# A change to a kernel

A Trainium2 kernel in Tile for eight cores. Each change is traced through the code before it is run; then its result is given, and at the end why.

## The inputs

From the reference program:

~~~python
D_MODEL = 2048
BATCH = 1
SEQ = 512
DEPTH = 1
BLK = 128
WINDOW = 128
HA = 16
KV_A = 2
G_A = HA // KV_A
DH_A = 64
HB = 8
DH_B = 64
N_BUCKETS = 32
MAX_DISTANCE = 128
H_BIAS = HA + HB
MEM_LEN = 256
HC = 4
DH_C = 128
D_FF = ((8 * D_MODEL // 3 + 255) // 256) * 256
QA_W = HA * DH_A
KVA_W = KV_A * DH_A
QB_W = HB * 2 * DH_B
VB_W = HB * 2 * DH_B
SPLITS = [QA_W, KVA_W, KVA_W, QB_W, QB_W, VB_W, D_MODEL, D_MODEL]
IN_WIDTH = sum(SPLITS)
SPLIT_IDX = [int(v) for v in np.cumsum(SPLITS)[:-1]]
LN_EPS = 1e-5
kernel_name = "hybrid_swa_sink_diffattn_deepnorm_layer"
_first_inputs = setup_float32
~~~

The reference program's inputs, by name, type and shape, before any split over the cores:

~~~text
x: bfloat16 [1, 512, 2048]
mem: bfloat16 [1, 256, 2048]
rel_bias_table: bfloat16 [32, 24]
w_in: bfloat16 [1, 2048, 8448]
sinks: bfloat16 [1, 16]
lambda_q1: bfloat16 [1, 64]
lambda_k1: bfloat16 [1, 64]
lambda_q2: bfloat16 [1, 64]
lambda_k2: bfloat16 [1, 64]
subln_w: bfloat16 [1, 128]
w_branch_a: bfloat16 [1, 1024, 2048]
w_branch_b: bfloat16 [1, 1024, 2048]
w_o: bfloat16 [1, 2048, 2048]
ln1_g: bfloat16 [1, 2048]
ln1_b: bfloat16 [1, 2048]
w_cq: bfloat16 [1, 2048, 512]
w_mem_kv: bfloat16 [1, 2048, 1024]
w_co: bfloat16 [1, 512, 2048]
ln2_g: bfloat16 [1, 2048]
ln2_b: bfloat16 [1, 2048]
w_gate_up: bfloat16 [1, 2048, 11264]
w_down: bfloat16 [1, 5632, 2048]
ln3_g: bfloat16 [1, 2048]
ln3_b: bfloat16 [1, 2048]
~~~

## The kernel

This version passes the check below.

~~~python
import math
import numpy as np
import ml_dtypes
import concourse.bass as bass
from concourse import mybir
from concourse.bass import AP
BF = mybir.dt.bfloat16
F32 = mybir.dt.float32
I32 = mybir.dt.int32
ACT = mybir.ActivationFunctionType
ALU = mybir.AluOpType
AX = mybir.AxisListType
G8 = [list(range(8))]
D = 2048
EPS = 1e-5
ALPHA = 2.0 ** 0.25
NEG = -1.0e30
FMAX = 3.4028234e38
def input_shard_spec():
    return {}
def _bias_onehots():
    x = np.arange(640)
    dist = 511 - x
    n = np.maximum(dist, 0)
    logv = np.log(np.maximum(n, 1).astype(np.float32) / np.float32(16)) / np.float32(math.log(128 / 16))
    large = np.minimum(16 + (logv * np.float32(16)).astype(np.int32), 31)
    bucket = np.where(n < 16, n, large)
    oh = np.zeros((33, 2, 640), np.float32)
    for i in range(640):
        if 0 <= dist[i] < 128:
            oh[bucket[i], 0, i] = 1.0
        else:
            oh[32, 0, i] = NEG
        if dist[i] >= 0:
            oh[bucket[i], 1, i] = 1.0
        else:
            oh[32, 1, i] = NEG
    return oh.astype(ml_dtypes.bfloat16)
def kernel(tc, ins, outs):
    nc = tc.nc
    x = ins["x"][0]
    mem = ins["mem"][0]
    w_in = ins["w_in"][0]
    wba_d, wbb_d, wo_d = ins["w_branch_a"][0], ins["w_branch_b"][0], ins["w_o"][0]
    wcq_d, wmkv_d, wco_d = ins["w_cq"][0], ins["w_mem_kv"][0], ins["w_co"][0]
    wgu_d, wdn_d = ins["w_gate_up"][0], ins["w_down"][0]
    out = outs[0][0]
    table = ins["rel_bias_table"]
    cst = np.concatenate([np.eye(128), np.eye(128)[::-1]], axis=1)
    cst_c = nc.inline_tensor(cst.astype(ml_dtypes.bfloat16), name="cstc")
    oh_c = nc.inline_tensor(_bias_onehots().reshape(33, 1280), name="ohc")
    gscr = nc.dram_tensor("gscr", [3, 1280], BF)
    sp, aq = nc.sync, nc.scalar
    pid = sp.partition_id()
    pidv = nc.vector.partition_id()
    import contextlib
    es = contextlib.ExitStack()
    with es:
        W = es.enter_context(tc.sbuf_pool(name="W", bufs=1))
        P2 = es.enter_context(tc.sbuf_pool(name="P2", bufs=2))
        S4 = es.enter_context(tc.sbuf_pool(name="S4", bufs=3))
        psM = es.enter_context(tc.psum_pool(name="psM", bufs=2))
        psA = es.enter_context(tc.psum_pool(name="psA", bufs=2))
        psB = es.enter_context(tc.psum_pool(name="psB", bufs=2))
        psC = es.enter_context(tc.psum_pool(name="psC", bufs=2))
        def wt(name, shape, dt=BF):
            return W.tile(shape, dt, name=name)
        bank = {id(psM): "m_ps", id(psA): "a_ps", id(psB): "b_ps", id(psC): "c_ps"}
        def ps(pool, shape, dt=F32):
            return pool.tile(shape, dt, name=bank[id(pool)])
        RA = wt("RA", [128, 15680])
        RB = wt("RB", [128, 16384])
        R1 = wt("R1", [128, 12288])
        wgt = wt("wg", [128, 11264])
        v4 = lambda r, o: r[:, o:o + 4096].rearrange("p (r a t) -> p r a t", r=8, a=2)
        x_all = [v4(RB, 0), v4(RB, 4096)]
        memT = RA[:, 0:4096].rearrange("p (r k t) -> p r k t", r=8, k=16)
        o_all = [v4(RA, 4160), v4(RB, 8192)]
        mix_all = [v4(RA, 8256), v4(RB, 12288)]
        cq_pay = [r[:, 4160:5184] for r in (RA, RB)]
        cq_all = [r[:, 5184:6208].rearrange("p (r t) -> p r t", r=8) for r in (RA, RB)]
        h2_all = [v4(RA, 0), v4(RB, 0)]
        hid_all = [r[:, 4160:14400].rearrange("p (j r t) -> p j r t", j=5, r=8) for r in (RA, RB)]
        hid5_all = [r[:, 14400:15424].rearrange("p (g t) -> p g t", g=4) for r in (RA, RB)]
        y3_all = [r[:, 0:4096].rearrange("p (b r t) -> p b r t", b=2, r=8) for r in (RA, RB)]
        kv_all = RA[:, 12352:14400].rearrange("p (r t) -> p r t", r=8)
        oc_all = [wt(f"oc_all{h}", [128, 8, 128]) for h in range(2)]
        st_all = [wt(f"st_all{i}", [128, 8, 4], F32) for i in range(4)]
        s3_all = [wt(f"s3_all{i}", [128, 8, 2], F32) for i in range(4)]
        xo = wt("xo", [128, 4, 256])
        xsrc = x[:, bass.ds(pid * 256, 256)].rearrange("(b p) c -> p b c", p=128)
        idfl = wt("idfl", [128, 256])
        ident, flip = idfl[:, 0:128], idfl[:, 128:256]
        oh = wgt[0:33, 1536:2816].rearrange("p (a b) -> p a b", a=2)
        tbl = wt("tbl", [33, 3])
        lt = wt("lt", [64, 4])
        skb = wt("skb", [128, 2])
        subw = wt("subw", [128, 1])
        ms = wgt[:, 1024:1536]
        kvw = wgt[:, 6656:10752].rearrange("p (k c) -> p k c", k=16)
        wka = R1[:, 0:1024].rearrange("p (k c) -> p k c", k=16)
        wv = R1[:, 3072:6144].rearrange("p (k c) -> p k c", k=16)
        grows = wt("grows", [8, 128])
        grow = wt("grow", [128, 6, 256])
        nc.vector.memset(tbl[32:33, :], 1.0)
        onesf = wt("onesf", [64, 128], F32)
        nc.vector.memset(onesf[:], 1.0)
        epsd = wt("epsd", [128, 2], F32)
        nc.vector.memset(epsd[:, 0:1], 4.0 * EPS * D * D)
        nc.vector.memset(epsd[:, 1:2], EPS * D * D)
        mhalf = wt("mhalf", [128, 2], F32)
        nc.vector.memset(mhalf[:], -0.5)
        QA, KA, VA, QB, KB, VB, GA, GB = 0, 1024, 1152, 1280, 2304, 3328, 4352, 6400
        outs_shared = [RA[:], RB[:], oc_all[0][:], oc_all[1][:]] + [s[:] for s in st_all + s3_all]
        cc = es.enter_context(tc.collective(replica_groups=G8, shared_outs=outs_shared, sems=40))
        es.enter_context(tc.manual_schedule())
        wqa, wqb, wkb, wmkv = (R1[:, o:o + 2048].rearrange("p (k c) -> p k c", k=16) for o in (1024, 6144, 8192, 10240))
        wga, wgb, wo = (wt(n, [128, 16, 256])[:] for n in ("wga", "wgb", "wo"))
        wba, wbb = (wt(n, [128, 8, 256])[:] for n in ("wba", "wbb"))
        wcq = wt("wcq", [128, 2, 512])
        wco = wt("wco", [128, 4, 256])
        free = {"PE": 0.0, "DVE": 0.0, "ACT": 1500.0, "Pool": 1000.0, "DMA": 700.0}
        ev = {}
        last_pe = []
        sem_i = [0]
        class Stage:
            def __init__(self, gen, ready=0.0):
                self.gen, self.ready, self.need, self.last = gen, ready, None, None
        cur = [Stage(None)]
        def account(name, dur, serial=True):
            st = cur[0]
            t = free[name]
            if st.last != name:
                t = max(t, st.ready + 100)
            elif serial:
                t = max(t, st.ready)
            free[name] = t + dur
            st.ready = max(st.ready, t + dur + (70 if name == "PE" else 0))
            st.last = name
        def width(ap):
            n = 1
            for d in ap.shape[1:]:
                n *= d
            return n
        class Engine:
            def __init__(self, engine, name, base, per, acc=0):
                self.engine, self.name, self.base, self.per, self.acc = engine, name, base, per, acc
            def __getattr__(self, op):
                real = getattr(self.engine, op)
                def call(*args, **kw):
                    inst = real(*args, **kw)
                    out = kw.get("out", args[0] if args else None)
                    n = width(kw["rhs"]) if op == "matmul" else width(out)
                    dur = self.base + self.per * n + (self.acc if "accum_out" in kw else 0)
                    account(self.name, dur, self.name != "PE")
                    if self.name == "PE":
                        last_pe[:] = [inst]
                    return inst
                return call
        pe = Engine(nc.tensor, "PE", 0, 0.512)
        ve = Engine(nc.vector, "DVE", 130, 0.8)
        sc = Engine(nc.scalar, "ACT", 80, 0.85, 90)
        gp = Engine(nc.gpsimd, "Pool", 150, 1.3)
        def use_dma(ns, lead):
            free["DMA"] = max(free["DMA"], max(cur[0].ready, lead)) + ns
            return free["DMA"]
        def spread(dst, src, pat, rearrange=False, **sizes):
            s = cc.sems[sem_i[0]]
            sem_i[0] += 1
            how = {"rearrange" if rearrange else "repeat": pat}
            inc = cc.remote_dma_broadcast_einops(dst, src, remote_sem=s, sizes=sizes or None, **how)
            cc.wait_inc(s, inc, acquire=[dst])
            st = cur[0]
            t = max(free["Pool"], st.ready) + 50
            free["Pool"] = t
            n = dst.shape[0] * width(dst) * (4 if dst.dtype == F32 else 2)
            st.ready = use_dma(n / 360, t + 400) + 400
            st.last = "DMA"
        def fire(name, at=None):
            ev[name] = cur[0].ready if at is None else at
        def run(stages):
            live = [Stage(g) for g in stages]
            while live or tails:
                live[0:0] = [Stage(g, cur[0].ready) for g in tails]
                tails.clear()
                best = soon = None
                for e in live:
                    if e.need is not None:
                        if e.need not in ev:
                            continue
                        e.ready = max(e.ready, ev[e.need])
                        e.need = None
                    if e.ready <= free["PE"] + AHEAD:
                        best = e
                        break
                    if soon is None or e.ready < soon.ready:
                        soon = e
                if best is None:
                    assert soon is not None, [e.need for e in live]
                    free["PE"] = soon.ready
                    best = soon
                cur[0] = best
                try:
                    kind, val = next(best.gen)
                except StopIteration:
                    live.remove(best)
                    continue
                if kind == "wait":
                    best.ready += val
                    best.last = None
                elif kind == "until":
                    best.ready = max(best.ready, val)
                elif kind == "need":
                    best.need = val
        AHEAD = 50
        STEP = ("step", 0)
        WAIT = lambda ns: ("wait", ns)
        NEED = lambda name: ("need", name)
        def rsqrt(v, shape):
            r = S4.tile(shape, F32, name="rs", bufs=4)
            gp.tensor_tensor(out=r[:], in0=v[:], in1=mhalf[:, 0:shape[1]], op=ALU.pow)
            return r
        def x_gather(h):
            yield NEED("xo" if h == 0 else "wga")
            px = ps(psC, [128, 2, 256], BF)
            for tb in range(2):
                for cb in range(2):
                    pe.transpose(px[:, cb, tb * 128:tb * 128 + 128], xo[:, 2 * h + tb, cb * 128:cb * 128 + 128], ident)
            xp = wgt[:, 5120 + h * 512:5632 + h * 512].rearrange("p (k t) -> p k t", k=2)
            (ve.tensor_copy if h == 0 else sc.copy)(xp, px[:])
            spread(x_all[h], xp, "R p a t -> S p R a t")
            fire(f"x{h}")
        mp = wgt[:, 6144:6656].rearrange("p (g j r) -> p g j r", g=4, j=4)
        def mem_gather():
            yield NEED("x1")
            yield NEED("ms")
            pm = ps(psC, [128, 4, 32, 4], BF)
            for j in range(4):
                pe.transpose(pm[:, j, :, :], ms[:, j * 128:(j + 1) * 128], ident)
            ve.tensor_copy(mp.rearrange("p g j r -> p j r g"), pm[:])
            spread(memT, mp.rearrange("p g j r -> p (g j) r"), "R p k t -> S p R k t")
            fire("mem")
        prod = wt("prod", [64, 2], F32)
        le = wt("le", [128, 2], F32)
        lam = wt("lam", [128, 1], F32)
        lab = wt("lab", [128, 1], F32)
        lamc = wt("lamc", [128, 2], F32)
        epss = wt("epss", [128, 1], F32)
        lim = wt("lim", [128, 1], F32)
        nsk = wt("nsk", [128, 2], F32)
        subs = wt("subs", [128, 1], F32)
        def lambdas():
            yield NEED("lt")
            ve.tensor_tensor(out=prod[:], in0=lt[:, 0:2], in1=lt[:, 2:4], op=ALU.mult)
            pl = ps(psC, [128, 2])
            pe.matmul(pl[:], lhsT=onesf[:], rhs=prod[:], start=True, stop=True)
            ve.tensor_scalar(le[:], pl[:], 88.0, None, op0=ALU.min)
            sc.activation(le[:], le[:], ACT.Exp)
            yield STEP
            ve.scalar_tensor_tensor(lam[:], le[:, 0:1], 0.2, le[:, 1:2], op0=ALU.add, op1=ALU.subtract)
            ve.scalar_tensor_tensor(lab[:], lam[:], -1.0, lam[:], op0=ALU.mult, op1=ALU.max)
            ve.tensor_scalar(lab[:], lab[:], 1.0, None, op0=ALU.max)
            ve.reciprocal(lamc[:, 0:1], lab[:])
            ve.scalar_tensor_tensor(lamc[:, 1:2], lam[:], -1.0, lamc[:, 0:1], op0=ALU.mult, op1=ALU.mult)
            ve.tensor_scalar(epss[:], lamc[:, 0:1], lamc[:, 0:1], EPS, op0=ALU.mult, op1=ALU.mult)
            ve.tensor_scalar(epss[:], epss[:], 1e-36, None, op0=ALU.max)
            ve.tensor_scalar(lim[:], lamc[:, 0:1], FMAX, lamc[:, 0:1], op0=ALU.mult, op1=ALU.mult)
            yield NEED("skb")
            ve.tensor_scalar(nsk[:], skb[:], -1.0, None, op0=ALU.mult)
            ve.tensor_scalar(subs[:], subw[:], 0.8, None, op0=ALU.mult)
            fire("lam")
        bias = wt("bias", [128, 1024])
        def biases():
            yield NEED("tbl")
            gsb = wgt[0:3, 2816:4096]
            ohf = oh.rearrange("p a b -> p (a b)")
            for c0, cn in ((0, 512), (512, 512), (1024, 256)):
                pg = ps(psC, [3, 512])
                pe.matmul(pg[:, 0:cn], lhsT=tbl[:], rhs=ohf[:, c0:c0 + cn], start=True, stop=True)
                ve.tensor_copy(gsb[:, c0:c0 + cn], pg[:, 0:cn])
            aq.dma_start(out=gscr[:, :], in_=gsb)
            tf = wgt[:, 4096:5120]
            aq.dma_start(out=tf[:, 0:512].rearrange("p (h j) -> p h j", h=2), in_=AP(gscr, 256, [[1, 128], [1280, 2], [1, 256]]))
            aq.dma_start(out=tf[:, 512:1024], in_=AP(gscr, 2560 + 640, [[1, 128], [1, 512]]))
            yield WAIT(6500)
            for i in range(2):
                pb = ps(psC, [128, 512])
                pe.matmul(pb[:], lhsT=flip, rhs=tf[:, i * 512:(i + 1) * 512], start=True, stop=True)
                sc.copy(bias[:, i * 512:(i + 1) * 512], pb[:])
            yield STEP
            fire("bias")
        qk = wt("qk", [128, 4, 512])
        qaT, kaT, qbT, kbT = (qk[:, i, :] for i in range(4))
        vsb = wt("vsb", [128, 4, 192])
        tg = wt("tg", [128, 2, 2, 512])
        def mm16(pool, w, src, m=128):
            p = ps(pool, [128, 256])
            for k in range(16):
                pe.matmul(p[0:m, :], lhsT=w(k), rhs=src[:, k // 2, k % 2, :], start=(k == 0), stop=(k == 15))
                if k % 4 == 3 and k < 15:
                    yield STEP
            return p
        def kv_weights():
            yield NEED("kvw")
            g = pidv // 4
            ve.tensor_copy(wka, kvw[:, :, bass.ds(g * 64, 64)])
            ve.tensor_copy(wv[:, :, 0:64], kvw[:, :, bass.ds(g * 64 + 128, 64)])
            fire("wkv")
        def proj_qkv(h):
            hs = slice(h * 256, h * 256 + 256)
            xa = x_all[h]
            yield NEED(f"x{h}")
            yield NEED("wqb")
            p = yield from mm16(psM, lambda k: wqb[:, k, :], xa)
            ve.tensor_scalar(qbT[:, hs], p[:], 0.125, None, op0=ALU.mult)
            yield NEED("wkb")
            p = yield from mm16(psM, lambda k: wkb[:, k, :], xa)
            sc.copy(kbT[:, hs], p[:])
            fire(f"qkb{h}")
            yield NEED("wkv")
            p = yield from mm16(psM, lambda k: wka[:, k, :], xa, 64)
            ve.tensor_copy(kaT[0:64, hs], p[0:64, :])
            sc.copy(kaT[64:128, hs], p[0:64, :])
            yield NEED("wqa")
            p = yield from mm16(psM, lambda k: wqa[:, k, :], xa)
            ve.tensor_scalar(qaT[:, hs], p[:], 0.125, None, op0=ALU.mult)
            fire(f"qka{h}")
            yield NEED("wv")
            for tb in range(2):
                p = ps(psM, [128, 192])
                for k in range(16):
                    pe.matmul(p[:], lhsT=xa[:, k // 2, k % 2, tb * 128:tb * 128 + 128], rhs=wv[:, k, :], start=(k == 0), stop=(k == 15))
                    if k % 4 == 3 and k < 15:
                        yield STEP
                sc.copy(vsb[:, 2 * h + tb, :], p[:])
                if tb == 0:
                    yield STEP
            fire(f"v{h}")
        def proj_gates(h):
            hs = slice(h * 256, h * 256 + 256)
            yield NEED(f"v{h}")
            for a, w in ((0, wga), (1, wgb)):
                yield NEED(("wga", "wgb")[a])
                for cb in range(2):
                    p = yield from mm16(psM, lambda k: w[:, k, cb * 128:cb * 128 + 128], x_all[h])
                    sc.activation(tg[:, a, cb, hs], p[:], ACT.Tanh, scale=0.5)
            fire(f"gates{h}")
        opay = [wt(f"opay{h}", [128, 2, 256]) for h in range(2)]
        def attn_a(h):
            yield NEED("bias")
            yield NEED("lam")
            yield NEED(f"qka{h}")
            if h:
                yield NEED("att_a")
            for n in (2 * h, 2 * h + 1):
                tb = n % 2
                qs = slice(n * 128, n * 128 + 128)
                lo = 0 if n > 0 else 128
                s = [ps(psA, [128, 256]) for _ in range(2)]
                mx = S4.tile([128, 2], F32, name="mx")
                for i in range(2):
                    pe.matmul(s[i][:, lo:], lhsT=qaT[i * 64:i * 64 + 64, qs], rhs=kaT[i * 64:i * 64 + 64, n * 128 - 128 + lo:n * 128 + 128], start=True, stop=True)
                for i in range(2):
                    ve.tensor_tensor_reduce(out=s[i][:, lo:], in0=s[i][:, lo:], in1=bias[:, i * 256 + lo:i * 256 + 256], scale=1.0, scalar=NEG, op0=ALU.add, op1=ALU.max, accum_out=mx[:, i:i + 1])
                nm = S4.tile([128, 2], F32, name="nm")
                ve.scalar_tensor_tensor(nm[:], mx[:], -1.0, nsk[:], op0=ALU.mult, op1=ALU.min)
                p = P2.tile([128, 2, 256], BF, name="p_a")
                sm = S4.tile([128, 4], F32, name="sm")
                ve.tensor_tensor(out=sm[:, 2:4], in0=nm[:], in1=nsk[:], op=ALU.subtract)
                yield STEP
                for i in range(2):
                    sc.activation(p[:, i, lo:], s[i][:, lo:], ACT.Exp, bias=nm[:, i:i + 1], accum_out=sm[:, i:i + 1])
                sc.activation(sm[:, 2:4], sm[:, 2:4], ACT.Exp)
                yield STEP
                dn = S4.tile([128, 2], F32, name="dn")
                ve.tensor_tensor(out=dn[:], in0=sm[:, 0:2], in1=sm[:, 2:4], op=ALU.add)
                ve.reciprocal(dn[:], dn[:])
                for i in range(2):
                    ve.tensor_scalar(p[:, i, lo:], p[:, i, lo:], dn[:, i:i + 1], None, op0=ALU.mult)
                yield STEP
                kbs = range(lo // 128, 2)
                pt = ps(psA, [128, 2, 2, 128], BF)
                for i in range(2):
                    for kb in kbs:
                        pe.transpose(pt[:, i, kb, :], p[:, i, kb * 128:kb * 128 + 128], ident)
                ptb = P2.tile([128, 2, 2, 128], BF, name="pt_a")
                sc.copy(ptb[:, :, lo // 128:, :], pt[:, :, lo // 128:, :])
                yield STEP
                yield NEED(f"v{h}")
                o = ps(psA, [128, 128])
                for i in range(2):
                    for j, kb in enumerate(kbs):
                        pe.matmul(o[i * 64:i * 64 + 64, :], lhsT=vsb[:, n - 1 + kb, 0:64], rhs=ptb[:, i, kb, :], start=(j == 0), stop=(kb == 1))
                ve.tensor_copy(opay[h][:, 0, tb * 128:tb * 128 + 128], o[:])
                yield STEP
            fire("att_a")
            spread(o_all[h][:, :, 0, :], opay[h][:, 0, :], "R p t -> S p R t")
            fire(f"oa{h}")
        def attn_b(h):
            yield NEED("bias")
            yield NEED("lam")
            yield NEED(f"qkb{h}")
            if h:
                yield NEED("att_b")
            for n in (2 * h, 2 * h + 1):
                tb = n % 2
                qs = slice(n * 128, n * 128 + 128)
                L = n * 128 + 128
                mx = S4.tile([128, 2], F32, name="mxb")
                ss = []
                for c in range(2):
                    s = ps(psB, [128, 512])
                    pe.matmul(s[:, 0:L], lhsT=qbT[c * 64:c * 64 + 64, qs], rhs=kbT[c * 64:c * 64 + 64, 0:L], start=True, stop=True)
                    ve.tensor_tensor_reduce(out=s[:, 0:L], in0=s[:, 0:L], in1=bias[:, 1024 - L:1024], scale=1.0, scalar=NEG, op0=ALU.add, op1=ALU.max, accum_out=mx[:, c:c + 1])
                    ss.append(s)
                nm = S4.tile([128, 2], F32, name="nmb")
                ve.tensor_scalar(nm[:], mx[:], -1.0, None, op0=ALU.mult)
                yield STEP
                p = P2.tile([128, 2, 512], BF, name="p_b")
                sm = S4.tile([128, 2], F32, name="smb")
                for c in range(2):
                    sc.activation(p[:, c, 0:L], ss[c][:, 0:L], ACT.Exp, bias=nm[:, c:c + 1], accum_out=sm[:, c:c + 1])
                yield STEP
                ve.reciprocal(sm[:], sm[:])
                ve.tensor_tensor(out=sm[:], in0=sm[:], in1=lamc[:], op=ALU.mult)
                a = P2.tile([128, 512], BF, name="a_b")
                ve.tensor_scalar(p[:, 1, 0:L], p[:, 1, 0:L], sm[:, 1:2], None, op0=ALU.mult)
                ve.scalar_tensor_tensor(a[:, 0:L], p[:, 0, 0:L], sm[:, 0:1], p[:, 1, 0:L], op0=ALU.mult, op1=ALU.add)
                yield STEP
                at = ps(psB, [128, 512], BF)
                for kb in range(n + 1):
                    pe.transpose(at[:, kb * 128:kb * 128 + 128], a[:, kb * 128:kb * 128 + 128], ident)
                atb = P2.tile([128, 512], BF, name="at_b")
                sc.copy(atb[:, 0:L], at[:, 0:L])
                yield STEP
                yield NEED(f"v{h}")
                o = ps(psB, [128, 128])
                for kb in range(n + 1):
                    pe.matmul(o[:], lhsT=atb[:, kb * 128:kb * 128 + 128], rhs=vsb[:, kb, 64:192], start=(kb == 0), stop=(kb == n))
                sq = P2.tile([128, 128], BF, name="sq_b")
                ms2 = S4.tile([128, 1], F32, name="ms2")
                sc.activation(sq[:], o[:], ACT.Square, accum_out=ms2[:])
                yield STEP
                v = S4.tile([128, 1], F32, name="v_b")
                ve.scalar_tensor_tensor(v[:], ms2[:], 1.0 / 128, epss[:], op0=ALU.mult, op1=ALU.add)
                r = rsqrt(v, [128, 1])
                r2 = S4.tile([128, 1], F32, name="r2")
                ve.scalar_tensor_tensor(r2[:], ms2[:], lim[:], r, op0=ALU.is_le, op1=ALU.mult)
                on = P2.tile([128, 128], BF, name="on_b")
                ve.tensor_scalar(on[:], o[:], r2[:], None, op0=ALU.mult)
                yield STEP
                ot = ps(psB, [128, 128], BF)
                pe.transpose(ot[:], on[:], ident)
                ve.tensor_scalar(opay[h][:, 1, tb * 128:tb * 128 + 128], ot[:], subs[:], None, op0=ALU.mult)
                yield STEP
            fire("att_b")
            spread(o_all[h][:, :, 1, :], opay[h][:, 1, :], "R p t -> S p R t")
            fire(f"ob{h}")
        hres = [wt(f"hres{h}", [128, 2, 256]) for h in range(2)]
        gf = wt("gf", [128, 8], F32)
        kvp = wt("kvp", [128, 256])
        kT = wt("kT", [128, 256])
        vT = wt("vT", [128, 256])
        vm = wt("vm", [128, 2, 128])
        def ln_weights():
            yield NEED("lnw")
            pt = ps(psC, [128, 8], BF)
            pe.transpose(pt[:], grows[:], ident[0:8, 0:8])
            ptv = pt[:].rearrange("p (i g b) -> p i g b", i=2, g=2)
            gfv = gf[:].rearrange("p (i g b) -> p i g b", i=2, g=2)
            ve.tensor_scalar(gfv[:, :, 0, :], ptv[:, :, 0, :], float(D), None, op0=ALU.mult)
            ve.tensor_copy(gfv[:, :, 1, :], ptv[:, :, 1, :])
            gr = grow[:].rearrange("p (i g) c -> p i g c", g=2)[:, :, 0, :]
            gp.tensor_scalar(gr, gr, float(D), None, op0=ALU.mult)
            yield STEP
        def mem_kv():
            yield NEED("mem")
            yield NEED("wmkv")
            p = ps(psM, [128, 256])
            for k in range(16):
                pe.matmul(p[:], lhsT=wmkv[:, k, :], rhs=memT[:, :, k, :], start=(k == 0), stop=(k == 15))
                if k % 4 == 3 and k < 15:
                    yield STEP
            sc.copy(kvp[:], p[:])
            fire("memkv")
            spread(kv_all, kvp[:], "R p t -> S p R t")
            yield STEP
            hc = pidv // 2
            ve.tensor_copy(kT[:], kv_all[:, bass.ds(hc, 1), :].rearrange("p a t -> p (a t)"))
            ve.tensor_copy(vT[:], kv_all[:, bass.ds(hc + 4, 1), :].rearrange("p a t -> p (a t)"))
            yield STEP
            pt = ps(psM, [128, 2, 128], BF)
            for j in range(2):
                pe.transpose(pt[:, j, :], vT[:, j * 128:j * 128 + 128], ident)
            ve.tensor_copy(vm[:], pt[:])
            yield STEP
            fire("vm")
        def layer_norm(h, li, pool, psums, res, res_scale, eps, send):
            st = S4.tile([128, 4], F32, name="lnst")
            y = S4.tile([128, 2, 256], F32, name=f"ln_y{h}", bufs=1)
            for tb in range(2):
                p = yield from psums(tb)
                ve.scalar_tensor_tensor(y[:, tb, :], res(tb), res_scale, p, op0=ALU.mult, op1=ALU.add, accum_out=st[:, tb:tb + 1])
                sq = P2.tile([128, 256], BF, name="ln_sq")
                sc.activation(sq[:], y[:, tb, :], ACT.Square, accum_out=st[:, 2 + tb:3 + tb])
            sa = st_all[2 * li + h]
            spread(sa[:], st[:], "R p f -> S p R f")
            yield STEP
            tot = S4.tile([128, 4], F32, name="lntot")
            ve.tensor_reduce(out=tot[:], in_=sa[:].rearrange("p r f -> p f r"), axis=AX.X, op=ALU.add)
            q = S4.tile([128, 2], F32, name="lnq")
            for tb in range(2):
                ve.scalar_tensor_tensor(q[:, tb:tb + 1], tot[:, tb:tb + 1], tot[:, tb:tb + 1], epsd[:, li:li + 1], op0=ALU.mult, op1=ALU.subtract)
            var = S4.tile([128, 2], F32, name="lnvar")
            ve.scalar_tensor_tensor(var[:], tot[:, 2:4], float(D), q[:], op0=ALU.mult, op1=ALU.subtract)
            mean = S4.tile([128, 2], F32, name="lnmean")
            ve.tensor_scalar(mean[:], tot[:, 0:2], 1.0 / D, None, op0=ALU.mult)
            r = rsqrt(var, [128, 2])
            n = P2.tile([128, 2, 256], BF, name=f"ln_n{h}", bufs=1)
            for tb in range(2):
                ve.tensor_scalar(n[:, tb, :], y[:, tb, :], mean[:, tb:tb + 1], r[:, tb:tb + 1], op0=ALU.subtract, op1=ALU.mult)
            yield STEP
            pt = ps(pool, [128, 2, 256], BF)
            for tb in range(2):
                for cb in range(2):
                    pe.transpose(pt[:, cb, tb * 128:tb * 128 + 128], n[:, tb, cb * 128:cb * 128 + 128], ident)
            pay = P2.tile([128, 2, 256], BF, name=f"ln_pay{h}", bufs=1)
            g0 = 4 * li
            sc.activation(pay[:, 0, :], pt[:, 0, :], ACT.Identity, scale=gf[:, g0:g0 + 1], bias=gf[:, g0 + 2:g0 + 3])
            ve.tensor_scalar(pay[:, 1, :], pt[:, 1, :], gf[:, g0 + 1:g0 + 2], gf[:, g0 + 3:g0 + 4], op0=ALU.mult, op1=ALU.add)
            send(pay)
            gp.tensor_tensor(out=n[:], in0=n[:], in1=grow[:, 2 * li:2 * li + 1, :].to_broadcast([128, 2, 256]), op=ALU.mult)
            gp.tensor_tensor(out=hres[h][:], in0=n[:], in1=grow[:, 2 * li + 1:2 * li + 2, :].to_broadcast([128, 2, 256]), op=ALU.add)
            return pay
        def chain(h):
            pool = psC if h == 0 else psB
            hs = slice(h * 256, h * 256 + 256)
            yield NEED(f"gates{h}")
            yield NEED("wba")
            yield NEED(f"oa{h}")
            mp_ = P2.tile([128, 2, 256], BF, name=f"ln_n{h}", bufs=1)
            mt = S4.tile([128, 2, 256], F32, name=f"ln_y{h}", bufs=1)
            for cb in range(2):
                p = ps(pool, [128, 256])
                for k in range(8):
                    pe.matmul(p[:], lhsT=wba[:, k, cb * 128:cb * 128 + 128], rhs=o_all[h][:, k, 0, :], start=(k == 0), stop=(k == 7))
                ve.scalar_tensor_tensor(mt[:, cb, :], tg[:, 0, cb, hs], 1.0, p[:], op0=ALU.add, op1=ALU.mult)
                yield STEP
            yield NEED("wbb")
            yield NEED(f"ob{h}")
            for cb in range(2):
                p = ps(pool, [128, 256])
                for k in range(8):
                    pe.matmul(p[:], lhsT=wbb[:, k, cb * 128:cb * 128 + 128], rhs=o_all[h][:, k, 1, :], start=(k == 0), stop=(k == 7))
                m = P2.tile([128, 256], F32, name="mixm")
                ve.scalar_tensor_tensor(m[:], tg[:, 1, cb, hs], 1.0, p[:], op0=ALU.add, op1=ALU.mult)
                ve.tensor_tensor(out=mp_[:, cb, :], in0=mt[:, cb, :], in1=m[:], op=ALU.add)
                yield STEP
            spread(mix_all[h], mp_[:], "R p a t -> S p R a t")
            fire(f"mix{h}")
            yield STEP
            yield NEED("wo")
            yield NEED("wcq")
            yield NEED("wco")
            yield NEED("lnw")
            def wo_ps(tb):
                p = ps(pool, [128, 256])
                for k in range(16):
                    pe.matmul(p[:], lhsT=mix_all[h][:, k // 2, k % 2, tb * 128:tb * 128 + 128], rhs=wo[:, k, :], start=(k == 0), stop=(k == 15))
                yield STEP
                return p[:]
            pay = yield from layer_norm(h, 0, pool, wo_ps, lambda tb: xo[:, 2 * h + tb, :], 2.0 * ALPHA, 4.0 * EPS, lambda pay: None)
            yield STEP
            cqp = cq_pay[h].rearrange("p (a t) -> p a t", a=4)
            for j in range(4):
                p = ps(pool, [128, 256])
                for a in range(2):
                    pe.matmul(p[:], lhsT=wcq[:, a, j * 128:j * 128 + 128], rhs=pay[:, a, :], start=(a == 0), stop=(a == 1))
                (ve.tensor_copy if j % 2 else sc.copy)(cqp[:, j, :], p[:])
                yield STEP
            spread(cq_all[h], cq_pay[h].rearrange("p (s t) -> p s t", s=8), "R p S t -> S p R t", rearrange=True)
            yield STEP
            yield NEED("vm")
            p = ps(pool, [128, 128])
            for r in range(8):
                pe.matmul(p[:], lhsT=ident, rhs=cq_all[h][:, r, :], start=(r == 0), stop=(r == 7))
            q = P2.tile([128, 128], BF, name="cq", tag="sq_b")
            ve.tensor_scalar(q[:], p[:], 128.0 ** -0.5, None, op0=ALU.mult)
            yield STEP
            s = ps(pool, [128, 256])
            pe.matmul(s[:], lhsT=q[:], rhs=kT[:], start=True, stop=True)
            nm = S4.tile([128, 1], F32, name="cnm")
            ve.tensor_reduce(out=nm[:], in_=s[:], axis=AX.X, op=ALU.max, negate=True)
            pr = P2.tile([128, 256], BF, name="cp")
            sm = S4.tile([128, 1], F32, name="csm")
            sc.activation(pr[:], s[:], ACT.Exp, bias=nm[:], accum_out=sm[:])
            yield STEP
            ve.reciprocal(sm[:], sm[:])
            ve.tensor_scalar(pr[:], pr[:], sm[:], None, op0=ALU.mult)
            yield STEP
            pt = ps(pool, [128, 256], BF)
            for j in range(2):
                pe.transpose(pt[:, j * 128:j * 128 + 128], pr[:, j * 128:j * 128 + 128], ident)
            ptb = P2.tile([128, 256], BF, name="cpt")
            ve.tensor_copy(ptb[:], pt[:])
            yield STEP
            o = ps(pool, [128, 128])
            for j in range(2):
                pe.matmul(o[:], lhsT=vm[:, j, :], rhs=ptb[:, j * 128:j * 128 + 128], start=(j == 0), stop=(j == 1))
            ocp = P2.tile([128, 128], BF, name="ocp", tag="on_b")
            sc.copy(ocp[:], o[:])
            spread(oc_all[h][:], ocp[:], "R p t -> S p R t")
            yield STEP
            yield STEP
            def co_ps(tb):
                p = ps(pool, [128, 256])
                for k in range(4):
                    pe.matmul(p[:], lhsT=oc_all[h][:, 2 * k + tb, :], rhs=wco[:, k, :], start=(k == 0), stop=(k == 3))
                yield STEP
                return p[:]
            def send_h2(pay):
                spread(h2_all[h], pay[:], "R p a t -> S p R a t")
                fire(f"h2_{h}")
            yield from layer_norm(h, 1, pool, co_ps, lambda tb: hres[h][:, tb, :], ALPHA, EPS, send_h2)
        wl = wbb.rearrange("p k c -> p (k c)").rearrange("p (k c) -> p k c", c=128)
        wg = wgt[:].rearrange("p (k c) -> p k c", k=16)
        wu = R1[:, 0:11264].rearrange("p (k c) -> p k c", k=16)
        flat = lambda t: t.rearrange("p k c -> p (k c)")
        wdn = [flat(f)[:, a:a + 2048].rearrange("p (r c) -> p r c", r=8) for f, a in ((wga, 0), (wga, 2048), (wgb, 0), (wgb, 2048), (wba, 0))]
        wdn5 = R1[:, 11264:12288].rearrange("p (g c) -> p g c", g=4)
        rows = lambda w: w.rearrange("(k p) c -> p k c", p=128)
        bulk = []
        sync = mybir.DependencyInfo(mybir.DependencyClass.Sync, mybir.DependencyReason.DATA)
        def load(dst, src, ns):
            d = sp.dma_start(out=dst, in_=src)
            if len(bulk) >= 2 and ns > 300:
                tc.add_manual_dep(d.ins, bulk[-2].ins.name, sync, reason="two bulk loads in flight")
            if last_pe and ns > 300:
                tc.add_manual_dep(d.ins, last_pe[0].ins.name, sync, reason="bulk loads leave room for exchanges")
            if ns > 300:
                bulk.append(d)
            use_dma(ns, free["PE"] + 700 if bulk[8:] else 0)
        def bulk_loads():
            def full(name, dst, w, parts, ns):
                kb = dst.shape[1] // parts
                return [(dst[:, i * kb:(i + 1) * kb, :], rows(w[i * kb * 128:(i + 1) * kb * 128, :]), ns / parts) for i in range(parts)] + [("fire", name)]
            own = lambda w, n, o=0: w[:, bass.ds(pid * n + o, n)]
            todo = [(xo[:, 0:2, :], xsrc[:, 0:2, :], 360), (idfl[:], cst_c[:, :], 190), ("fire", "xo")]
            todo += full("wqb", wqb, own(w_in, 128, QB), 2, 2900)
            todo += [(tbl[0:32, 0:2], table[:, bass.ds(pid * 2, 2)], 20), (tbl[0:32, 2:3], table[:, bass.ds(pid + 16, 1)], 20)]
            todo += [("fire", "tbl")] + full("wkb", wkb, own(w_in, 128, KB), 2, 2900)
            todo += [(lt[:, i:i + 1], ins[nm].rearrange("a d -> d a"), 30) for i, nm in enumerate(("lambda_q1", "lambda_q2", "lambda_k1", "lambda_k2"))]
            todo += [("fire", "lt")]
            todo += [(skb[:], ins["sinks"][0:1, bass.ds(pid * 2, 2)].to_broadcast([128, 2]), 60)]
            todo += [(subw[:], ins["subln_w"].rearrange("a d -> d a"), 60), ("fire", "skb")]
            todo += full("kvw", kvw, w_in[:, KA:KA + 256], 2, 3100) + full("wqa", wqa, own(w_in, 128, QA), 2, 2900)
            todo += full("wv", wv[:, :, 64:192], own(w_in, 128, VB), 2, 2900)
            todo += [(xo[:, 2:4, :], xsrc[:, 2:4, :], 360)]
            todo += full("wga", wga, own(w_in, 256, GA), 2, 3100) + full("wgb", wgb, own(w_in, 256, GB), 2, 3100)
            todo += [(ms, mem[bass.ds(pid * 32, 32), :].rearrange("r (g c) -> r g c", g=4), 360), ("fire", "ms")]
            todo += full("wmkv", wmkv, own(wmkv_d, 128), 2, 2900)
            todo += full("wba", wba, own(wba_d, 256), 1, 1550) + full("wbb", wbb, own(wbb_d, 256), 1, 1550)
            todo += full("wo", wo, own(wo_d, 256), 2, 3100)
            todo += [(wcq[:], rows(wcq_d[bass.ds(pid * 256, 256), :]), 750), ("fire", "wcq")] + full("wco", wco[:], own(wco_d, 256), 1, 750)
            for i, nm in enumerate(("ln1_g", "ln1_b", "ln2_g", "ln2_b", "ln3_g", "ln3_b")):
                src = ins[nm][0, bass.ds(pid * 256, 256)]
                if i < 4:
                    todo += [(grows[2 * i:2 * i + 2, :], src.rearrange("(b p) -> b p", p=128), 20)]
                todo += [(grow[:, i, :], ins[nm][0:1, bass.ds(pid * 256, 256)].to_broadcast([128, 256]), 190)]
            todo += [("fire", "lnw"), ("need", "bias"), ("need", "v1"), ("need", "memkv")]
            for c0, cn in ((0, 384), (384, 320)):
                for kk in range(4):
                    ks = slice(kk * 512, kk * 512 + 512)
                    for t, o in ((wg, 0), (wu, 5632)):
                        todo += [(t[:, kk * 4:kk * 4 + 4, c0:c0 + cn], rows(wgu_d[ks, bass.ds(pid * 704 + o + c0, cn)]), cn * 2.9)]
                todo += [("fire", f"wgu{c0}")]
            todo += [("need", "gates0"), ("need", "gates1"), ("need", "mix1")]
            for j in range(5):
                todo += [(wdn[j], wdn_d.rearrange("(r f) c -> f r c", r=8)[j * 128:(j + 1) * 128, :, bass.ds(pid * 256, 256)], 1550), ("fire", f"wdn{j}")]
            for r in range(8):
                todo += [(wdn5[r * 16:(r + 1) * 16], wdn_d[r * 704 + 640:(r + 1) * 704, bass.ds(pid * 256, 256)].rearrange("(g p) c -> p g c", p=16), 90)]
            todo += [("fire", "wdn5")]
            for one in todo:
                if one[0] == "fire":
                    fire(one[1], free["DMA"] + 1000)
                    continue
                if one[0] == "need":
                    yield NEED(one[1])
                    continue
                while len(bulk) >= 2 and free["PE"] < free["DMA"] - 2000:
                    yield ("until", free["DMA"] - 1800)
                load(*one)
        def wl_copy():
            yield NEED("wgu384")
            yield NEED("mix1")
            ve.tensor_copy(wl[:, :, 0:64], wg[:, :, 640:704])
            ve.tensor_copy(wl[:, :, 64:128], wu[:, :, 640:704])
            fire("wl")
        def ffn_up(h):
            yield NEED(f"h2_{h}")
            def act(pg, pu, m, dst, pat, **sz):
                th = P2.tile([128, 256], BF, name="f_th", tag="pt_a")
                sc.activation(th[0:m, :], pg, ACT.Tanh, scale=0.5)
                r = P2.tile([128, 256], F32, name="f_r", tag="p_a")
                ve.scalar_tensor_tensor(r[0:m, :], th[0:m, :], 1.0, pg, op0=ALU.add, op1=ALU.mult)
                hp = P2.tile([128, 256], BF, name="f_h", tag="at_b")
                ve.scalar_tensor_tensor(hp[0:m, :], r[0:m, :], 0.5, pu, op0=ALU.mult, op1=ALU.mult)
                spread(dst, hp[0:m, :], pat, **sz)
            for j in range(5):
                yield NEED("wgu0" if j < 3 else "wgu384")
                pool = psM if j % 2 == 0 else psA
                pg = yield from mm16(pool, lambda k: wg[:, k, j * 128:j * 128 + 128], h2_all[h])
                pu = yield from mm16(pool, lambda k: wu[:, k, j * 128:j * 128 + 128], h2_all[h])
                act(pg[:], pu[:], 128, hid_all[h][:, j, :, :], "R p t -> S p R t")
            yield NEED("wl")
            p = yield from mm16(psA, lambda k: wl[:, k, :], h2_all[h])
            act(p[0:64, :], p[64:128, :], 64, hid5_all[h], "R (g p) t -> S (R p) g t", g=4)
            fire(f"hid{h}")
        def ffn_down(h):
            yield NEED(f"hid{h}")
            for tb in range(2):
                ts = slice(tb * 128, tb * 128 + 128)
                p = ps(psM, [128, 256])
                for j in range(5):
                    yield NEED(f"wdn{j}")
                    for r in range(8):
                        pe.matmul(p[:], lhsT=hid_all[h][:, j, r, ts], rhs=wdn[j][:, r, :], start=(j == 0 and r == 0), stop=False)
                    yield STEP
                yield NEED("wdn5")
                for g in range(4):
                    pe.matmul(p[:], lhsT=hid5_all[h][:, g, ts], rhs=wdn5[:, g, :], start=False, stop=(g == 3))
                yield STEP
                tails.append(tail(h, tb, p))
        def tail(h, tb, p):
            st = S4.tile([128, 2], F32, name="y3st")
            y = P2.tile([128, 256], F32, name="y3")
            ve.scalar_tensor_tensor(y[:], hres[h][:, tb, :], ALPHA, p[:], op0=ALU.mult, op1=ALU.add, accum_out=st[:, 0:1])
            sq = P2.tile([128, 256], BF, name="ln_sq")
            sc.activation(sq[:], y[:], ACT.Square, accum_out=st[:, 1:2])
            sa = s3_all[2 * h + tb]
            spread(sa[:], st[:], "R p f -> S p R f")
            yield STEP
            tot = S4.tile([128, 2], F32, name="l3t")
            ve.tensor_reduce(out=tot[:], in_=sa[:].rearrange("p r f -> p f r"), axis=AX.X, op=ALU.add)
            q = S4.tile([128, 1], F32, name="l3q")
            ve.scalar_tensor_tensor(q[:], tot[:, 0:1], tot[:, 0:1], epsd[:, 1:2], op0=ALU.mult, op1=ALU.subtract)
            var = S4.tile([128, 1], F32, name="l3v")
            ve.scalar_tensor_tensor(var[:], tot[:, 1:2], float(D), q[:], op0=ALU.mult, op1=ALU.subtract)
            mean = S4.tile([128, 1], F32, name="l3m")
            ve.tensor_scalar(mean[:], tot[:, 0:1], 1.0 / D, None, op0=ALU.mult)
            r = rsqrt(var, [128, 1])
            ve.scalar_tensor_tensor(y[:], y[:], mean[:], grow[:, 4, :], op0=ALU.subtract, op1=ALU.mult)
            yo = P2.tile([128, 256], BF, name="y3o")
            ve.scalar_tensor_tensor(yo[:], y[:], r, grow[:, 5, :], op0=ALU.mult, op1=ALU.add)
            dst = y3_all[h][:, tb, :, :]
            spread(dst, yo[:], "R p t -> S p R t")
            yield STEP
            t0 = (2 * h + tb) * 128
            for q in range(2):
                sp.dma_start(out=out[t0:t0 + 128, q * 1024:q * 1024 + 1024].rearrange("p (r t) -> p r t", r=4), in_=dst[:, 4 * q:4 * q + 4, :])
        tails = []
        aq.dma_start(out=oh, in_=oh_c[:, :].rearrange("p (a b) -> p a b", a=2))
        stages = [x_gather(0), bulk_loads(), kv_weights(), biases(), lambdas(), proj_qkv(0)]
        stages += [attn_b(0), attn_a(0), chain(0), attn_b(1), attn_a(1), chain(1)]
        stages += [x_gather(1), mem_gather(), ln_weights(), wl_copy(), proj_gates(0), proj_qkv(1), mem_kv(), proj_gates(1)]
        stages += [ffn_up(0), ffn_up(1), ffn_down(0), ffn_down(1)]
        run(stages)
~~~

## The check

Each version is built for the chip and then run in the instruction-level simulator with its race detector on. The run must end, and the outputs must be finite and agree with the reference within bounds. A version can fail by a data race, a semaphore race, a deadlock, NaN or inf, wrong values, a read of memory that it has not written, or a refusal by the build. The simulator fills memory that was never written with NaN and refuses most reads of bytes that still belong to an earlier tile. Tile gives a tile its slot at its first write; tiles of one tag take their slots in the order in which the code first writes them, while other ready work may be reordered; a deadlock over slots is found when the kernel is built.

## Change 1, to the kernel above

~~~diff
--- before.py
+++ after.py
@@ -212,6 +212,8 @@
                     best.ready = max(best.ready, val)
                 elif kind == "need":
                     best.need = val
+        def relax():
+            cur[0].ready, cur[0].last = free["PE"], "PE"
         AHEAD = 50
         STEP = ("step", 0)
         WAIT = lambda ns: ("wait", ns)
@@ -313,18 +315,22 @@
             yield NEED("wqb")
             p = yield from mm16(psM, lambda k: wqb[:, k, :], xa)
             ve.tensor_scalar(qbT[:, hs], p[:], 0.125, None, op0=ALU.mult)
+            relax()
             yield NEED("wkb")
             p = yield from mm16(psM, lambda k: wkb[:, k, :], xa)
             sc.copy(kbT[:, hs], p[:])
             fire(f"qkb{h}")
+            relax()
             yield NEED("wkv")
             p = yield from mm16(psM, lambda k: wka[:, k, :], xa, 64)
             ve.tensor_copy(kaT[0:64, hs], p[0:64, :])
             sc.copy(kaT[64:128, hs], p[0:64, :])
+            relax()
             yield NEED("wqa")
             p = yield from mm16(psM, lambda k: wqa[:, k, :], xa)
             ve.tensor_scalar(qaT[:, hs], p[:], 0.125, None, op0=ALU.mult)
             fire(f"qka{h}")
+            relax()
             yield NEED("wv")
             for tb in range(2):
                 p = ps(psM, [128, 192])
@@ -334,6 +340,7 @@
                         yield STEP
                 sc.copy(vsb[:, 2 * h + tb, :], p[:])
                 if tb == 0:
+                    relax()
                     yield STEP
             fire(f"v{h}")
         def proj_gates(h):
@@ -344,7 +351,9 @@
                 for cb in range(2):
                     p = yield from mm16(psM, lambda k: w[:, k, cb * 128:cb * 128 + 128], x_all[h])
                     sc.activation(tg[:, a, cb, hs], p[:], ACT.Tanh, scale=0.5)
-            fire(f"gates{h}")
+                    if cb:
+                        fire(f"gates{h}{a}")
+                    relax()
         opay = [wt(f"opay{h}", [128, 2, 256]) for h in range(2)]
         def attn_a(h):
             yield NEED("bias")
@@ -484,16 +493,18 @@
             sc.copy(kvp[:], p[:])
             fire("memkv")
             spread(kv_all, kvp[:], "R p t -> S p R t")
-            yield STEP
+            fire("kv")
+            relax()
+        def mem_values():
+            yield NEED("kv")
             hc = pidv // 2
             ve.tensor_copy(kT[:], kv_all[:, bass.ds(hc, 1), :].rearrange("p a t -> p (a t)"))
             ve.tensor_copy(vT[:], kv_all[:, bass.ds(hc + 4, 1), :].rearrange("p a t -> p (a t)"))
             yield STEP
-            pt = ps(psM, [128, 2, 128], BF)
+            pt = ps(psC, [128, 2, 128], BF)
             for j in range(2):
                 pe.transpose(pt[:, j, :], vT[:, j * 128:j * 128 + 128], ident)
             ve.tensor_copy(vm[:], pt[:])
-            yield STEP
             fire("vm")
         def layer_norm(h, li, pool, psums, res, res_scale, eps, send):
             st = S4.tile([128, 4], F32, name="lnst")
@@ -503,6 +514,8 @@
                 ve.scalar_tensor_tensor(y[:, tb, :], res(tb), res_scale, p, op0=ALU.mult, op1=ALU.add, accum_out=st[:, tb:tb + 1])
                 sq = P2.tile([128, 256], BF, name="ln_sq")
                 sc.activation(sq[:], y[:, tb, :], ACT.Square, accum_out=st[:, 2 + tb:3 + tb])
+                if tb == 0:
+                    relax()
             sa = st_all[2 * li + h]
             spread(sa[:], st[:], "R p f -> S p R f")
             yield STEP
@@ -535,7 +548,7 @@
         def chain(h):
             pool = psC if h == 0 else psB
             hs = slice(h * 256, h * 256 + 256)
-            yield NEED(f"gates{h}")
+            yield NEED(f"gates{h}0")
             yield NEED("wba")
             yield NEED(f"oa{h}")
             mp_ = P2.tile([128, 2, 256], BF, name=f"ln_n{h}", bufs=1)
@@ -545,8 +558,10 @@
                 for k in range(8):
                     pe.matmul(p[:], lhsT=wba[:, k, cb * 128:cb * 128 + 128], rhs=o_all[h][:, k, 0, :], start=(k == 0), stop=(k == 7))
                 ve.scalar_tensor_tensor(mt[:, cb, :], tg[:, 0, cb, hs], 1.0, p[:], op0=ALU.add, op1=ALU.mult)
+                relax()
                 yield STEP
             yield NEED("wbb")
+            yield NEED(f"gates{h}1")
             yield NEED(f"ob{h}")
             for cb in range(2):
                 p = ps(pool, [128, 256])
@@ -555,7 +570,9 @@
                 m = P2.tile([128, 256], F32, name="mixm")
                 ve.scalar_tensor_tensor(m[:], tg[:, 1, cb, hs], 1.0, p[:], op0=ALU.add, op1=ALU.mult)
                 ve.tensor_tensor(out=mp_[:, cb, :], in0=mt[:, cb, :], in1=m[:], op=ALU.add)
-                yield STEP
+                if cb == 0:
+                    relax()
+                    yield STEP
             spread(mix_all[h], mp_[:], "R p a t -> S p R a t")
             fire(f"mix{h}")
             yield STEP
@@ -577,7 +594,9 @@
                 for a in range(2):
                     pe.matmul(p[:], lhsT=wcq[:, a, j * 128:j * 128 + 128], rhs=pay[:, a, :], start=(a == 0), stop=(a == 1))
                 (ve.tensor_copy if j % 2 else sc.copy)(cqp[:, j, :], p[:])
-                yield STEP
+                if j < 3:
+                    relax()
+                    yield STEP
             spread(cq_all[h], cq_pay[h].rearrange("p (s t) -> p s t", s=8), "R p S t -> S p R t", rearrange=True)
             yield STEP
             yield NEED("vm")
@@ -674,7 +693,7 @@
                     for t, o in ((wg, 0), (wu, 5632)):
                         todo += [(t[:, kk * 4:kk * 4 + 4, c0:c0 + cn], rows(wgu_d[ks, bass.ds(pid * 704 + o + c0, cn)]), cn * 2.9)]
                 todo += [("fire", f"wgu{c0}")]
-            todo += [("need", "gates0"), ("need", "gates1"), ("need", "mix1")]
+            todo += [("need", "gates01"), ("need", "gates11"), ("need", "mix1")]
             for j in range(5):
                 todo += [(wdn[j], wdn_d.rearrange("(r f) c -> f r c", r=8)[j * 128:(j + 1) * 128, :, bass.ds(pid * 256, 256)], 1550), ("fire", f"wdn{j}")]
             for r in range(8):
@@ -712,13 +731,14 @@
                 pg = yield from mm16(pool, lambda k: wg[:, k, j * 128:j * 128 + 128], h2_all[h])
                 pu = yield from mm16(pool, lambda k: wu[:, k, j * 128:j * 128 + 128], h2_all[h])
                 act(pg[:], pu[:], 128, hid_all[h][:, j, :, :], "R p t -> S p R t")
+                relax()
             yield NEED("wl")
             p = yield from mm16(psA, lambda k: wl[:, k, :], h2_all[h])
             act(p[0:64, :], p[64:128, :], 64, hid5_all[h], "R (g p) t -> S (R p) g t", g=4)
             fire(f"hid{h}")
-        def ffn_down(h):
+        def ffn_down(h, blocks=(0, 1)):
             yield NEED(f"hid{h}")
-            for tb in range(2):
+            for tb in blocks:
                 ts = slice(tb * 128, tb * 128 + 128)
                 p = ps(psM, [128, 256])
                 for j in range(5):
@@ -731,6 +751,19 @@
                     pe.matmul(p[:], lhsT=hid5_all[h][:, g, ts], rhs=wdn5[:, g, :], start=False, stop=(g == 3))
                 yield STEP
                 tails.append(tail(h, tb, p))
+        def dense():
+            yield from proj_qkv(0)
+            yield from proj_gates(0)
+            yield from proj_qkv(1)
+            yield from mem_kv()
+            yield from proj_gates(1)
+            yield from ffn_up(0)
+            early = ev.get("h2_1", 1e9) > free["PE"] + 500
+            if early:
+                yield from ffn_down(0, (0,))
+            yield from ffn_up(1)
+            yield from ffn_down(0, (1,) if early else (0, 1))
+            yield from ffn_down(1)
         def tail(h, tb, p):
             st = S4.tile([128, 2], F32, name="y3st")
             y = P2.tile([128, 256], F32, name="y3")
@@ -760,8 +793,7 @@
                 sp.dma_start(out=out[t0:t0 + 128, q * 1024:q * 1024 + 1024].rearrange("p (r t) -> p r t", r=4), in_=dst[:, 4 * q:4 * q + 4, :])
         tails = []
         aq.dma_start(out=oh, in_=oh_c[:, :].rearrange("p (a b) -> p a b", a=2))
-        stages = [x_gather(0), bulk_loads(), kv_weights(), biases(), lambdas(), proj_qkv(0)]
+        stages = [x_gather(0), bulk_loads(), kv_weights(), biases(), lambdas()]
         stages += [attn_b(0), attn_a(0), chain(0), attn_b(1), attn_a(1), chain(1)]
-        stages += [x_gather(1), mem_gather(), ln_weights(), wl_copy(), proj_gates(0), proj_qkv(1), mem_kv(), proj_gates(1)]
-        stages += [ffn_up(0), ffn_up(1), ffn_down(0), ffn_down(1)]
+        stages += [x_gather(1), mem_gather(), ln_weights(), mem_values(), wl_copy(), dense()]
         run(stages)
~~~

### Trace

1. Hunks, in order.
   - `relax()`: sets the running stage's `ready` to `free["PE"]` and `last` to "PE". It issues no instruction.
   - `proj_qkv`: five `relax()` calls. psM tiles, `qk`, `vsb`.
   - `proj_gates`: `gates{h}` becomes `gates{h}0` and `gates{h}1`. psM, `tg`.
   - `mem_kv` is split: `fire("kv")`, and a new stage `mem_values` with `kT`, `vT`, `vm`. Its transpose tile moves from psM to psC.
   - `layer_norm`: a `relax()` after tb 0.
   - `chain`: waits on `gates{h}0`, later on `gates{h}1`. Relaxes are added, and the yields after the last cb of the mix loop and after j = 3 of the cq loop go.
   - `bulk_loads`: needs `gates01` and `gates11`.
   - `ffn_up`: a relax per j. `ffn_down`: a `blocks` argument.
   - `dense()`: one generator runs every projection and FFN stage in sequence, with an optional early half of `ffn_down(0)`.
   - The `stages` list changes accordingly.

2. What `relax` can alter. Python builds the program, and `run` only chooses which generator emits next. Data dependencies between emitted instructions point backwards. Two things can therefore break: a read emitted before its write, or a slot whose earlier tile still has an access to be emitted. The following steps look for those two.

3. Event names. `fire(f"gates{h}{a}")` runs under `if cb:`, after both Tanh activations of that a. It yields "gates00", "gates01", "gates10", "gates11". `chain` reads `tg[:, 0, cb, hs]` after `gates{h}0`, and `tg[:, 1, cb, hs]` after `gates{h}1`. The loads of `wdn` over `wga` and `wgb` need "gates01" and "gates11", the last readers for h = 0 and 1. No waiter on the old name is left. Closed.

4. psM under `dense`. Formerly several generators held psM tiles across yields; now one generator allocates them all.
   - `mm16` holds p over its `yield STEP`s and the caller reads it before the next `mm16`. First trip: p1 in slot 0, read by `ve.tensor_scalar`. Second trip: slot 1. The third trip's wait is on a read already emitted.
   - `ffn_up` with even j holds pg while pu is built: two tiles, two slots, both read in `act` before the next allocation.
   - mem_values no longer uses psM.

   Holding is strictly reduced here.

5. Early `ffn_down(0, (0,))`. It ends with `tails.append(tail(h, tb, p))`, and p is read only in the tail. Then `ffn_up(1)` allocates pg and pu. Can pu be emitted first, wanting p's slot? After the append `dense` reaches `yield NEED("h2_1")`. `run` then inserts the tail at the front of `live` with `cur[0].ready`, which is the ready value of `dense`. The ready value of `dense` can only rise when the need is met. The tail comes first in the scan, and `e.ready < soon.ready` is strict, so the tail's first step is emitted ahead of `dense`. That step contains `ve.scalar_tensor_tensor(y[:], ..., p[:], ...)` with no yield before it. The same holds at `yield NEED("hid1")` and at `yield NEED("wdn0")` for the next tb. No relax stands between append and yield. Closed.

6. Which halves are computed. With `early` true: blocks (0,), then (1,). With it false: (0, 1). Then `ffn_down(1)`. Each (h, tb) occurs once. Exchange count: x 2, mem 1, oa 2, ob 2, kv 1, mix 2, statistics 4, cq 2, oc 2, h2 2, FFN 12, tails 8, which is 40, and `sems=40`. The choice depends on the time model alone, not on `pid`, so all cores emit one order.

7. Remote overwrites with the early half. tail(0, 0) broadcasts into `y3_all[0]`, RA 0:2048, which is also `h2_all[0]`. Could a peer still be reading h2 in `ffn_up(0)`? The tail first receives `sa` from all cores. A peer's contribution comes from its `ffn_down(0)` matmuls, and those follow its `ffn_up(0)` matmuls. The Trainium skill, in its tensor engine page, says matmuls start and complete in program order. h2 has therefore been read everywhere. `hid_all[0]` starts at RA 4160, outside the target. tail(1, ·) writes RB 0:4096 after `ffn_up(1)` by the same argument.

8. Other overlapped regions under the split gates. `cq_all[1]` (RB 5184:6208) lies over `x_all[1]` (RB 4096:8192), whose last readers are the gates(1) matmuls. A core's mix1 payload reads `tg[:, 0]` and `tg[:, 1]`, so its arrival proves all four gate matmul groups done. cq1 follows mix1 from all cores. `h2_all[1]` over `x_all[0]`: gates(0) precedes gates(1) in `dense`. `h2_all[0]` over `memT`: chain waits on "vm", hence on kv payloads from every core. `hid_all[0]` at j = 4 starts at 4160 + 4·2048 = 12352, exactly `kv_all`. Those bytes were copied to `kT` and `vT`, which feed every core's oc, and h2_0 needs all oc. Closed.

9. `mem_values`. `fire("kv")` follows `spread(kv_all, ...)`, so the reads of `kv_all` are emitted after the exchange and its `wait_inc`. `kT` and `vT` are written before the yield, `vm` before `fire("vm")`, and chain reads them after `NEED("vm")`. The psC tile is bf16 [128, 2, 128], 512 bytes of a 2 KiB bank, and the PE transposes write it in unit steps.

10. psC holders. Does mem_values' tile make a slot cycle? Only chain(0) keeps a psC tile across a yield, in `wo_ps` and `co_ps`. The tiles of x_gather, mem_gather, ln_weights, biases, lambdas and mem_values are read before their next yield. With p of `wo_ps` in one slot, the other slot always has its readers emitted, so a further tile can take it. If slots went strictly in turn, two foreign tiles inside one chain(0) yield (ln_weights and mem_values) would be needed to fail. That window is one yield wide. A residual risk, not a shown fault.

11. psB: attn_b(1) and chain(1). `ss` holds both psB slots across a yield, so a chain(1) tile there could be a cycle. Counting from v1: attn_b n = 2 has about 2 µs left, and the n = 3 score tiles are held from about 2 to 4 µs. gates10 needs mem_kv (16·131 ns = 2.1 µs) and then two gate groups (4.2 µs), so at least 6.3 µs, and oa1 needs attn_a's second block plus an exchange. Later attn_b holds just `o`, one slot, leaving the other. If attn_b were delayed several µs such a cycle could return. By these estimates it stays apart.

12. psA: `ffn_up(0)` j = 1 takes two psA tiles over yields, and attn_a(1) also holds two. `dense` reaches `ffn_up(0)` after proj_gates(1) and after h2_0, which requires chain(0)'s cross attention with several exchanges. attn_a(1) needs only qka1 and v1, and sits earlier in `live`. It has finished by then.

13. `gf` before its read. chain(0) and ln_weights both wait on "lnw". chain(0) yields in `wo_ps` with ready at `free["PE"]` + 70, above `AHEAD` = 50, so ln_weights can be picked there unless a stage before it in `live` is ready; likely it is picked there or at the yield after the statistics exchange, before `gf` is read. The new relax after tb 0 is followed by matmuls that raise `ready` again.

14. Removed yields: at cb = 1 of the mix loop and j = 3 of cq, the `spread` follows the payload writes directly, and data dependencies order it. `wl_copy` and the `wdn` loads still follow mix1 and hence the last reads of `wbb` and `wba`. Cyclic needs: chain(1) and bulk_loads depend on `dense` only up to gates11, so the early half's wait on `wdn0` resolves.

15. Forecast: no misordered access and no certain slot cycle was found. The riskiest new access is chain(1)'s earlier a-loop in psB beside attn_b(1), kept apart by `yield NEED(f"gates{h}0")` coming after mem_kv and two gate groups. Next is the early tail's write over `h2_all[0]`, closed by the statistics exchange. A deadlock over slots is the remaining possibility; a pass is expected.

Verdict before the run: it passes the check (chance of passing: 77 in 100).

### Result

The version passed the check.

## Why change 1 passed

A near version deadlocked:

~~~text
concourse.bass_interp.DeadlockException: Deadlock detected!
Tile m_ps_1787 (needed by I-1788, InstMatmult from kernel.py::151) is waiting for a slot of tag 'm_ps' (without tag= or offset=, a tile's tag is its name) of pool 'psM' (bufs=2); all of that tag's slots are held by m_ps_1715, m_ps_1731.
If the tiles on a line above must be live at the same time, raise bufs= for their tag or give some of them another tag.
Core 0, ins I-1789, InstMatmult from kernel.py::151 deadlocked waiting for instruction I-1788, InstMatmult from kernel.py::151 to start in instruction I-1789
[cut]
~~~

From that version to this one (the hunks that bear on the fault; one other is left out):

~~~diff
--- before.py
+++ after.py
@@ -494,14 +494,16 @@
             fire("memkv")
             spread(kv_all, kvp[:], "R p t -> S p R t")
-            yield STEP
+            fire("kv")
+            relax()
+        def mem_values():
+            yield NEED("kv")
             hc = pidv // 2
             ve.tensor_copy(kT[:], kv_all[:, bass.ds(hc, 1), :].rearrange("p a t -> p (a t)"))
             ve.tensor_copy(vT[:], kv_all[:, bass.ds(hc + 4, 1), :].rearrange("p a t -> p (a t)"))
             yield STEP
-            pt = ps(psM, [128, 2, 128], BF)
+            pt = ps(psC, [128, 2, 128], BF)
             for j in range(2):
                 pe.transpose(pt[:, j, :], vT[:, j * 128:j * 128 + 128], ident)
             ve.tensor_copy(vm[:], pt[:])
-            yield STEP
             fire("vm")
         def layer_norm(h, li, pool, psums, res, res_scale, eps, send):
@@ -750,4 +752,17 @@
                 yield STEP
                 tails.append(tail(h, tb, p))
+        def dense():
+            yield from proj_qkv(0)
+            yield from proj_gates(0)
+            yield from proj_qkv(1)
+            yield from mem_kv()
+            yield from proj_gates(1)
+            yield from ffn_up(0)
+            early = ev.get("h2_1", 1e9) > free["PE"] + 500
+            if early:
+                yield from ffn_down(0, (0,))
+            yield from ffn_up(1)
+            yield from ffn_down(0, (1,) if early else (0, 1))
+            yield from ffn_down(1)
         def tail(h, tb, p):
             st = S4.tile([128, 2], F32, name="y3st")
@@ -779,7 +794,6 @@
         tails = []
         aq.dma_start(out=oh, in_=oh_c[:, :].rearrange("p (a b) -> p a b", a=2))
-        stages = [x_gather(0), bulk_loads(), kv_weights(), biases(), lambdas(), proj_qkv(0)]
+        stages = [x_gather(0), bulk_loads(), kv_weights(), biases(), lambdas()]
         stages += [attn_b(0), attn_a(0), chain(0), attn_b(1), attn_a(1), chain(1)]
-        stages += [x_gather(1), mem_gather(), ln_weights(), wl_copy(), proj_gates(0), proj_qkv(1), mem_kv(), proj_gates(1)]
-        stages += [ffn_up(0), ffn_up(1), ffn_down(0), ffn_down(1)]
+        stages += [x_gather(1), mem_gather(), ln_weights(), mem_values(), wl_copy(), dense()]
         run(stages)
~~~

The place most easily broken is psM. `psM` has `bufs=2`, and `mm16` keeps its tile open across `yield STEP`: the evacuating read is emitted only after k = 15. Three generators with half-filled tiles would need three slots.

In the near version the projections, `mem_kv` and the FFN stages were separate entries in `stages`, so `run` could switch among them inside those yields. Its message says `m_ps_1787`, needed by I-1788, found both slots held by `m_ps_1715` and `m_ps_1731`, with I-1789 behind it. Likely the holders' remaining matmuls sat behind I-1788 on the PE queue; the message does not name the generators.

Here `dense()` runs those stages by `yield from`, so one generator makes every `m_ps` tile and reads one or two before asking for a third. `mem_values` runs beside it, so its `pt` moved to `ps(psC, ...)`. A tail's read of its down-projection tile is emitted ahead of the next step of `dense`, because the tail enters `live` at the front with the `ready` of `dense`, which is then at a `yield NEED`.

The kernel before the change also had the separate generators; likely only the modelled `ready` times, without `relax()`, kept a third tile from opening. The rule comes from the description of the check and the message: a tile takes a slot at its first write, and a slot frees only after its holder's last access.

On a chip. No chip run of this version is shown, and a pass in the simulator leaves that open.

The trace in hindsight. The forecast was right. Step 4 decided it: "one generator allocates them all", with `ffn_up` holding two tiles at most; step 5 closed the tail's late read.

Step 12 is false in "needs only qka1 and v1": `attn_a(1)` also waits on "bias", "lam" and, through `if h:`, on "att_a". Its conclusion survives. Step 2 is too narrow in "Two things can therefore break": a new order of emission can also let a peer's exchange land on a region that is still being read, which no dependency inside one core orders; steps 7 and 8 check that case.

The other numbers recount: 40 exchanges, 12352, 512 bytes, 2.1 and 6.3 µs. Step 11 rests on estimated durations, "about 2 µs left" being a guess, and step 10 leaves slot order open. The pass settles both for this schedule only. Step 15 named psB as the riskiest and did not name psM, where the near version failed; in this version steps 4 and 5 had already closed psM.

To carry over. When stages that hold PSUM accumulators across yields are rescheduled, count how many tiles of one tag can be half-filled or unread at once, over all generators, against `bufs`. Putting all users of the tag in one sequential generator lets that count be read from its code whatever the time model says; a read left to another generator, as in `tail`, must be checked separately.
